# A change to a kernel

A Trainium2 kernel in raw Bass. Each change is traced through the code before it is run; then its result is given, and at the end why.

## The inputs

From the reference program:

~~~python
D_MODEL = 1024
BATCH = 1
SEQ = 512
DEPTH = 4
CHUNK = 64
QBLOCK = 128
ROPE_THETA = 10000.0
NORM_EPS = 1e-6
N_MIXERS = 3
A_HEADS = 8
A_QK_DIM = 64
A_V_DIM = 2 * A_QK_DIM
A_WIDTH = A_HEADS * A_V_DIM
A_QK_WIDTH = A_HEADS * 2 * A_QK_DIM
A_IN = 2 * A_QK_WIDTH + A_WIDTH + A_WIDTH
B_WIDTH = D_MODEL
B_CONV = 31
B_IN = 3 * B_WIDTH
C_HEADS = 8
C_NOPE = 128
C_ROPE = 64
C_QK = C_NOPE + C_ROPE
C_V = 128
C_Q_LORA = 256
C_KV_LORA = 128
C_WIDTH = C_HEADS * C_V
C_IN = C_Q_LORA + C_KV_LORA + C_ROPE + C_WIDTH
N_A = (DEPTH + 2) // 3
N_B = (DEPTH + 1) // 3
N_C = DEPTH // 3
DEPTH_2 = 1
EPS = 1e-6
POOL_WINDOWS = (2, 4, 8, 16)
POOL_WIDTH = D_MODEL
POOL_GROUP = POOL_WIDTH // len(POOL_WINDOWS)
LRU_WIDTH = D_MODEL
LRU_BLOCKS = 16
LRU_BLOCK = LRU_WIDTH // LRU_BLOCKS
CONV_WIDTH = 4
LRU_C = 8.0
SB_HEADS = 8
SB_HEAD_DIM = 128
SB_WIDTH = SB_HEADS * SB_HEAD_DIM
Q_BLOCK = 128
N_BRANCH = 3
IN_COLS = POOL_WIDTH + LRU_WIDTH + 3 * SB_WIDTH + N_BRANCH * D_MODEL
def setup_inputs(seed=0):
    out = dict(first_inputs(seed))
    for name, value in second_inputs(seed + 1).items():
        if name != "x":
            out[name + "_2"] = value
    return out
def setup_inputs(seed=0):
    import zlib
    import numpy as np
    out = dict(_drawn_inputs(seed))
    spreads = {}
    factors = {'a_norm_g': 4.236,
     'a_q_norm_g': 8.0,
     'a_k_norm_g': 8.0,
     'a_sub_norm_g': 8.0,
     'b_norm_g': 8.0,
     'b_b_in': 8.0,
     'b_conv_b': 8.0,
     'b_ln_g': 8.0,
     'b_ln_b': 8.0,
     'c_norm_g': 8.0,
     'c_cq_norm_g': 8.0,
     'c_ckv_norm_g': 8.0,
     'c_q_norm_g': 8.0,
     'c_k_norm_g': 8.0,
     'norm_mix_2': 20.537,
     'b_gate_2': 64.0,
     'b_rg_2': 200.0,
     'b_ig_2': 200.0,
     'q_norm_2': 61.849,
     'k_norm_2': 64.0,
     'norm_ffn_2': 20.483,
     'pool_scale_2': 6.674,
     'conv_b_2': 64.0}
    for name, (base, spread) in spreads.items():
        noise = np.random.default_rng([zlib.crc32(name.encode()), seed]).standard_normal(out[name].shape)
        drawn = base * np.exp(spread * noise) if base else spread * noise
        out[name] = __import__('jax').numpy.asarray(drawn.astype(out[name].dtype))
    for name, factor in factors.items():
        out[name] = (out[name] * factor).astype(out[name].dtype)
    return out
~~~

## The kernel

This version passes the check below. Parts that the changes do not touch are left out, as marked.

~~~python
import math
from contextlib import ExitStack
import numpy as np
import concourse.bass as bass
from concourse import mybir
F32 = mybir.dt.float32
F32R = mybir.dt.float32r
BF16 = mybir.dt.bfloat16
ACT = mybir.ActivationFunctionType
ALU = mybir.AluOpType
AX_X = mybir.AxisListType.X
P = 128
SEQ = 512
DM = 1024
DC = DM // P
QT = SEQ // P
HEADS = 8
TPB = 16
EPS = 1e-6
DFF = 2816
FC = DFF // P
CONV = 31
PE_TAPS = 7
LCONV = 4
WINDOWS = (2, 4, 8, 16)
MASKED = -2.0 ** 127
BLOCKS_HEADS = 2 * HEADS
BLOCKS_OUT = DC * DC // TPB
BLOCKS_CONV = 3 * DC * DC // TPB
BLOCKS_LATENT = 2 + 2 * (HEADS // 2)
BLOCKS_BRANCH = DC
BLOCKS_LRU = 3 * DC // 2
BLOCKS_UP = FC
BLOCKS_DOWN = 12
N_BLOCKS = (2 * (BLOCKS_HEADS + BLOCKS_OUT) + BLOCKS_CONV + BLOCKS_OUT + BLOCKS_LATENT + BLOCKS_OUT
            + BLOCKS_HEADS + BLOCKS_BRANCH + BLOCKS_LRU + BLOCKS_BRANCH + BLOCKS_OUT + BLOCKS_UP + BLOCKS_DOWN)
VECS = [
# ... lines 38 to 44 left out
VEC_AT = {}
for _n, _c in VECS:
    VEC_AT[_n] = (sum(c for _, c in VECS[:[n for n, _ in VECS].index(_n)]), _c)
N_VEC = sum(c for _, c in VECS)
TABLES = [("cos", SEQ), ("sin", SEQ), ("ident", P), ("mean128", P), ("mean64", P), ("turn", P),
          ("mask_chunk", P), ("mask_causal", P), ("inv_count", 4 * 16)]
TABLE_AT = {}
for _n, _c in TABLES:
    TABLE_AT[_n] = (sum(c for _, c in TABLES[:[n for n, _ in TABLES].index(_n)]), _c)
N_TABLE = sum(c for _, c in TABLES)
def build(nc: bass.Bass, w_stream, x_in, vec_in, table_in, w_pool_in, w_lru_in, out):
    with ExitStack() as ctx:
        sems = {}
        def S(name):
            if name not in sems:
                sems[name] = ctx.enter_context(nc.semaphore(name.replace(".", "_")))
            return sems[name]
        top = [(nc.sbuf_base + 31) // 32 * 32]
        def at(name, shape, dt=F32, offset=None):
            size = int(np.prod(shape[1:])) * (2 if dt == BF16 else 4)
            size = (size + 31) // 32 * 32
            if offset is None:
                offset = top[0]
                top[0] += size
            return nc.alloc_sbuf_tensor_at(name, list(shape), dt, offset=offset)
# ... lines 70 to 91 left out
        def V(name, c=0, n=1):
            a = VEC_AT[name][0] + c
            return vec[:, a:a + n] if isinstance(a, int) else vec[:, bass.ds(a, n)]
        def T(name):
            a, n = TABLE_AT[name]
            return tab[:, a:a + n]
# ... lines 98 to 100 left out
            def __init__(self, prefix, start=work):
                self.prefix, self.at = prefix, start
            def __call__(self, name, shape, dt=F32):
                size = int(np.prod(shape[1:])) * 4
                t = at(f"{self.prefix}_{name}", shape, dt, self.at)
                self.at += (size + 31) // 32 * 32
                assert self.at <= work_end, (self.prefix, name, self.at - work_end)
                return t
        def attention_area(kind, ai=0):
            A = Area(f"{kind}{ai}")
            b = {"y_hi": A("y_hi", [P, DC, SEQ], F32R), "y_lo": A("y_lo", [P, DC, SEQ], F32R)}
            if kind == "S":
                b["pool"] = A("pool", [P, DC, SEQ])
            names = ["qn", "kn", "sq_q", "sq_k", "q", "k", "v_t", "v", "out"]
            if kind == "A":
                names += ["rot1", "rot2", "gate", "sq_o"]
            if kind == "C":
                names += ["gate", "qrn", "q_rope", "k_rope"]
                b["sq_r"], b["rot2"], b["rot1"] = sq_x[0], sq_x[1], sq_sum
                b["cq_hi"], b["cq_lo"] = A("cq_hi", [P, 2, SEQ], F32R), A("cq_lo", [P, 2, SEQ], F32R)
                b["ckv_hi"], b["ckv_lo"] = A("ckv_hi", [P, SEQ], F32R), A("ckv_lo", [P, SEQ], F32R)
            factors = ["q", "k"] + (["q_rope", "k_rope"] if kind == "C" else [])
            for s in names:
                if s in factors:
                    b[s + "_lo"] = at(f"{kind}{ai}_{s}_lo", [P, SEQ], F32R, A.at)
                    b[s] = A(s, [P, SEQ])
                    b[s + "_hi"] = A(s + "_hi", [P, SEQ], F32R)
                else:
                    b[s] = A(s, [P, SEQ])
            b["root_q"], b["root_k"], b["root_o"], b["root_r"] = b["q"], b["k"], b["out"], b.get("rot2")
            n_p = {"A": 4, "C": 2, "S": 5}[kind]
            b["p"] = [A(f"p{i}", [P, SEQ - P if kind == "C" and i == 0 else SEQ]) for i in range(n_p)]
            b["w"] = A("w", [P, 1280])
            b["wt"] = A("wt", [P, 1280])
            b["neg_max"] = A("neg_max", [P, 8])
            b["sums"] = A("sums", [P, 8])
            b["rsum"] = A("rsum", [P, 8])
            b["gq"], b["gk"] = A("gq", [P, 2]), A("gk", [P, 2])
            if kind == "C":
                b["turn_q"], b["turn_k"] = V("a0_lq", 0, P), V("a0_lk", 0, P)
            if kind == "A":
                b["turn_q"], b["turn_k"] = A("turn_q", [P, P])[:], A("turn_k", [P, P])[:]
                b["sub_g"] = A("sub_g", [P, 1])
                b["lam"] = A("lam", [P, 8])
                b["lprod"] = A("lprod", [P, P])
# ... lines 146 to 150 left out
        B = {"y_hi": b_area("y_hi", [P, DC, SEQ], F32R), "y_lo": b_area("y_lo", [P, DC, SEQ], F32R),
# ... lines 152 to 161 left out
        M = {"lru_hi": s_area("lru_hi", [P, DC, SEQ], F32R), "lru_lo": s_area("lru_lo", [P, DC, SEQ], F32R),
# ... lines 163 to 170 left out
        F = {"hi": f_area("hi", [P, FC, SEQ], F32R), "lo": f_area("lo", [P, FC, SEQ], F32R),
             "up": f_area("up", [P, SEQ])}
        PB = ctx.enter_context(nc.psum_tensor("proj", [P, 4, SEQ], F32))
        AX = ctx.enter_context(nc.psum_tensor("aux", [P, 4, SEQ], F32))
# ... lines 175 to 189 left out
        N_OF = [(t + 1) * P for t in range(QT)]
        W_AT = [0, 128, 384, 768]
        WT_AT = [0, 512, 896, 1152]
        WT_COPY = [(0, 512), (512, 384), (896, 384)]
        class Steps:
            def __init__(self, eng, sem):
                self.eng, self.sem, self.base, self.n = eng, sem, 0, 0
            def __call__(self, ins):
                self.n += 1
                ins.then_inc(self.sem, 1)
                self.eng.wait_ge(self.sem, self.base + self.n)
            def behind(self, ins):
                self.n += 1
                ins.then_inc(self.sem, 1)
                self.eng.wait_ge(self.sem, self.base + self.n - 1)
            def all(self):
                self.eng.wait_ge(self.sem, self.base + self.n)
            def enter(self, i, per):
                self.saved, self.per = self.base + self.n, per
                self.base, self.n = self.saved + i * per, 0
            def leave(self, turns):
                assert self.n == self.per, (self.n, self.per)
                self.base, self.n = self.saved + turns * self.per, 0
# ... lines 213 to 215 left out
            def load(n, slot):
                sp.dma_start(w_raw[slot][:], w_stream[bass.ds(n, 1)].rearrange("a p f -> p (a f)"))\
                    .then_inc(S(f"raw_landed{slot}"), 16)
# ... lines 219 to 235 left out
            def split(slot, n, first):
                pool.wait_ge(S(f"raw_landed{slot}"), 16 * n + 16)
                for half in range(2):
                    tiles = slice(half * TPB // 2, (half + 1) * TPB // 2)
                    raw = w_raw[slot][:, tiles.start * P:tiles.stop * P]
                    hi, lo = (w[slot][:, tiles, :].rearrange("p t c -> p (t c)") for w in (w_hi, w_lo))
                    if not first:
                        pool.wait_ge(S(f"w_used{slot}"), 2 * n - 1 + half)
                        pool.sem_inc(S("halves_begun"), 1)
                    pool.tensor_scalar(hi, raw, 1.0, 0.0, ALU.mult, ALU.add).then_inc(S(f"w_rounded{slot}"), 1)
                    pool.wait_ge(S(f"w_rounded{slot}"), 2 * n + 1 + half)
                    pool.tensor_tensor(lo, raw, hi.bitcast(F32), ALU.subtract).then_inc(S(f"w_split{slot}"), 1)
# ... lines 248 to 255 left out
        def _(pe):
            def bank(b, n_used):
                if not (isinstance(n_used, int) and n_used == 0):
                    pe.wait_ge(S(f"bank_drained{b}"), n_used)
            def block_split(slot, n, half=1):
                pe.wait_ge(S(f"w_split{slot}"), 2 * n + 1 + half)
# ... lines 262 to 276 left out
            def h_ready(r):
                return lambda kc: pe.wait_ge(S("h_lo"), DC * r + kc + 1)
            def statistics(r):
                if r == 0:
                    pe.wait_ge(S("tab_landed"), 16)
                    pe.wait_ge(S("consts"), 3)
                pe.wait_ge(S("x_sum"), DC * (r + 1))
                pe.matmul(AX[:, 3, :], mean128, sq_sum[:], start=True, stop=True).then_inc(S("x_summed"), 1)
# ... lines 285 to 294 left out
                def product(out_ap, q, k, part, start):
                    for i_, (l, r_) in enumerate((("_hi", "_hi"), ("_lo", "_hi"), ("_hi", "_lo"))):
                        pe.matmul(out_ap, b[q + l][part, rows], b[k + r_][part, 0:N], start=(start and i_ == 0), stop=False)
# ... lines 298 to 311 left out
            def mix(kind, b, n, cur):
                pe.wait_ge(S("wt_copied"), 3 * n)
                if cur:
                    pe.wait_ge(S("k_ready"), n + 1)
                for kb in range(QT):
                    N = (QT - kb) * P
                    mm = pe.matmul(AX[:, 3, kb * P:SEQ], b["v"][:, kb * P:(kb + 1) * P],
                                   b["wt"][:, WT_AT[kb]:WT_AT[kb] + N], start=(kb == 0), stop=(kb == QT - 1))
                mm.then_inc(S("mixed"), 1)
            def out_sum(b, na):
                pe.wait_ge(S("o_squared"), na)
                pe.matmul(AX[:, 1, :], mean128, b["sq_o"][:], start=True, stop=True).then_inc(S("o_summed"), 1)
            def head(kind, b, n, na, wn, un, cur, prev, e=0, pair=None, r=None):
                first_h = h_ready(r) if r is not None else None
                if cur:
# ... lines 327 to 358 left out
                if cur:
# ... lines 360 to 369 left out
                    sums_of = mean64 if kind == "A" else mean128
                    pe.matmul(AX[:, 0, :], sums_of, b["sq_q"][:], start=True, stop=True).then_inc(S("q_summed"), 1)
                    if kind == "A":
                        pe.matmul(AX[:, 1, :], b["turn_q"], b["qn"][:], start=True, stop=True).then_inc(S("q_turned"), 1)
                    if kind == "C" and e == 0:
                        pe.wait_ge(S("qr_squared"), pair + 1)
                        pe.matmul(AX[:, 1, :], mean64, b["sq_r"][:], start=True, stop=True).then_inc(S("qr_summed"), 1)
                        pe.matmul(AX[:, 2, :], b["turn_q"], b["qrn"][:], start=True, stop=True).then_inc(S("qr_turned"), 1)
                    if kind == "C":
                        bank(2, un[2])
# ... lines 380 to 388 left out
                    if kind == "A":
                        pe.matmul(AX[:, 2, :], mean64, b["sq_k"][:], start=True, stop=True).then_inc(S("k_summed"), 1)
                        pe.matmul(AX[:, 3, :], b["turn_k"], b["kn"][:], start=True, stop=True).then_inc(S("k_turned"), 1)
                    else:
                        pe.matmul(AX[:, 3, :], mean128, b["sq_k"][:], start=True, stop=True).then_inc(S("k_summed"), 1)
                if cur:
                    bank(3, un[3])
# ... lines 396 to 398 left out
                    def last_tile(kcs):
                        mm = tile(PB[:, 3, :], 1, j0, *h, kcs, k1=7, frees=(0 if kind == "C" and e == 1 and kcs[0] == 0 else None))
                        if kcs[-1] == 7:
                            mm.then_inc(S("bank_ready3"), 1)
                    if not prev:
                        last_tile(K8)
                    else:
                        last_tile(K8[:5])
                        if late:
                            pe.wait_ge(S("qr_ready"), pair + 1)
                        turn_weights(kind, b, n, cur, (0, 1))
                        last_tile(K8[5:6])
# ... lines 411 to 414 left out
                    else:
                        pe.wait_ge(S("q_ready"), n + 1)
                    for j in range(QT):
                        mm = pe.transpose(AX[:, 0, j * P:(j + 1) * P], b["v_t"][:, j * P:(j + 1) * P], ident)
# ... lines 419 to 427 left out
            def turn_weights(kind, b, n, cur, groups):
                pe.wait_ge(S("weights"), 4 * n)
                frees = {"A": ["q_ready", "q_ready", "k_ready"], "C": ["q_ready", None, None], "S": ["q_ready", None, None]}[kind]
                for j in groups:
                    kbs = ((0,), (1,), (2, 3))[j]
                    if cur and frees[j]:
                        pe.wait_ge(S(frees[j]), n + 1)
                    for kb in kbs:
                        for t in range(kb, QT):
                            a = WT_AT[kb] - WT_COPY[j][0] + (t - kb) * P
                            mm = pe.transpose(AX[:, j, a:a + P], b["w"][:, W_AT[t] + kb * P:W_AT[t] + (kb + 1) * P], ident)
                    mm.then_inc(S("turned"), 1)
            def project_out(w0, u, y, y_wait, last_head=None, given=2):
                early = K8[:7] if last_head else []
# ... lines 442 to 472 left out
                    def pair_body(p, r_, first):
                        for e in range(2):
                            un = [u0[0] + 2 * p + e, u0[1] + 3 * p + (2 if e else 0), u0[2] + 2 * p + e, u0[3] + 2 * p + e]
                            head(kind, b, n0 + 2 * p + e, 0, w0 + p, un, True, not (first and e == 0), e, p, r_ if e == 0 else None)
# ... lines 477 to 498 left out
            def y_of(b, n_last):
                hi_lo = (lambda kc: b["y_hi"][:, kc, :], lambda kc: b["y_lo"][:, kc, :])
                return hi_lo, lambda kc: pe.wait_ge(S("y_lo"), n_last - HEADS + kc + 1)
            def attention_layer(kind, phase, b, r):
                last = heads(kind, phase, b, r)
                y, y_wait = y_of(b, HEAD0[phase] + HEADS)
                project_out(*plan[phase + "o"], y, y_wait, last, given=1)
# ... lines 506 to 552 left out
            pe.matmul(AX[:, 0, :], mean128, b["sq_q"][:], start=True, stop=False)
            pe.matmul(AX[:, 0, :], mean128, b["sq_k"][:], start=False, stop=True).then_inc(S("cin_summed"), 1)
            pe.wait_ge(S("cin_squared"), 3)
            pe.matmul(AX[:, 1, :], mean128, b["v"][:], start=True, stop=True).then_inc(S("cin_summed"), 1)
            pe.wait_ge(S("cin_squared"), 4)
            pe.matmul(AX[:, 2, :], mean64, b["sq_r"][:], start=True, stop=True).then_inc(S("cin_summed"), 1)
            pe.wait_ge(S("rstd_ready"), 3)
            pe.matmul(AX[:, 3, :], b["turn_k"], b["k"][:], start=True, stop=True).then_inc(S("cin_summed"), 1)
# ... lines 561 to 649 left out
        def _(act):
            step = Steps(act, S("scalar_step"))
            LOG_EXP = "natural_log_exp_and_others"
            act.preload_act_table_set(LOG_EXP)
            def inverse_root(y, squared, means, scale, event):
                step(act.activation(y, means, ACT.Ln, bias=eps[:], scale=scale))
                step(act.activation(y, y, ACT.Exp, scale=-0.5))
                act.activation(squared, y, ACT.Square).then_inc(S(event), 1)
            def prepare(r, norm, u=None):
                for m in range(DC):
                    if u is None:
                        act.wait_ge(S(f"x_landed{m // 4}"), 16)
                    else:
                        act.wait_ge(S(f"bank_drained{m % 4}"), u[m % 4] + m // 4 + 1)
                    act.activation(h_hi[:, m, :], x[:, m, :], ACT.Copy, scale=V(norm, m)).then_inc(S("h_hi"), 1)
                    if m >= 2:
                        act.wait_ge(S("x_sum"), DC * r + m - 1)
# ... lines 667 to 670 left out
            def head(kind, b, n, na, un, cur, prev, idx=None, e=0, pair=None):
# ... lines 672 to 692 left out
                def final_exp(t):
                    N = N_OF[t]
                    act.wait_ge(S("log_w"), 4 * na - 4 + t + 1)
                    act.activation(b["w"][:, W_AT[t]:W_AT[t] + N], b["p"][2 + t % 2][:, 0:N], ACT.Exp)\
                        .then_inc(S("weights"), 1)
                if cur:
                    act.wait_ge(S("bank_drained0"), un[0] + 1)
                    act.activation(b["sq_q"][:], b["qn"][:], ACT.Square).then_inc(S("q_squared"), 1)
                    if kind == "C" and e == 0:
                        act.wait_ge(S("bank_drained1"), un[1] + 1)
                        act.activation(b["sq_r"][:], b["qrn"][:], ACT.Square).then_inc(S("qr_squared"), 1)
                if prev:
                    for t in (0, 1):
# ... lines 706 to 709 left out
                if cur:
                    act.wait_ge(S("bank_drained1"), un[1] + (2 if kind == "C" and e == 0 else 1))
                    act.activation(b["sq_k"][:], b["kn"][:], ACT.Square).then_inc(S("k_squared"), 1)
                if prev:
                    for t in (2, 3):
# ... lines 715 to 718 left out
                if cur:
                    act.wait_ge(S("q_summed"), n + 1)
                    inverse_root(b["sq_q"][:], b["root_q"][:], AX[:, 0, :], 1.0, "q_rs")
                    if kind == "C" and e == 0:
                        act.wait_ge(S("qr_summed"), pair + 1)
                        inverse_root(b["sq_r"][:], b["root_r"][:], AX[:, 1, :], 1.0, "qr_rs")
                    act.wait_ge(S("k_summed"), n + 1)
                    k_sums = AX[:, 2, :] if kind == "A" else AX[:, 3, :]
                    inverse_root(b["sq_k"][:], b["root_k"][:], k_sums, 1.0, "k_rs")
                    if kind == "C" and e == 0:
                        act.wait_ge(S("qr_ready"), pair + 1)
                        act.activation(b["q_rope_hi"][:], b["q_rope"][:], ACT.Copy).then_inc(S("qr_hi"), 1)
                    act.wait_ge(S("q_ready"), n + 1)
                    act.activation(b["q_hi"][:], b["q"][:], ACT.Copy).then_inc(S("q_hi"), 1)
                if prev:
                    for j, (a, size) in enumerate(WT_COPY):
                        act.wait_ge(S("turned"), 3 * n - 3 + j + 1)
                        act.activation(b["wt"][:, a:a + size], AX[:, j, 0:size], ACT.Copy).then_inc(S("wt_copied"), 1)
                if cur:
                    act.wait_ge(S("k_ready"), n + 1)
                    act.activation(b["k_hi"][:], b["k"][:], ACT.Copy).then_inc(S("k_hi"), 1)
                if prev:
# ... lines 741 to 757 left out
                if cur and kind != "S":
                    act.wait_ge(S("bank_drained3"), un[3] + 1)
                    act.activation(b["gate"][:], b["gate"][:], ACT.Silu).then_inc(S("gate_act"), 1)
                    act.preload_act_table_set(LOG_EXP)
            def heads(kind, phase, b):
# ... lines 763 to 765 left out
                    def pair_body(p, first, per=None):
                        for e in range(2):
                            un = [u0[0] + 2 * p + e, u0[1] + 3 * p + (2 if e else 0), u0[2] + 2 * p + e, u0[3] + 2 * p + e]
                            head(kind, b, n0 + 2 * p + e, 0, un, True, not (first and e == 0), 2 * p + e - 1, e, p)
# ... lines 770 to 784 left out
            def lambda_exp(b, r):
                act.wait_ge(S("lam_dots"), r)
                act.activation(b["lam"][:, 2:4], b["lam"][:, 0:2], ACT.Exp).then_inc(S("lam_exp"), 1)
# ... lines 788 to 811 left out
            act.wait_ge(S("mean_summed"), 1)
            act.activation(B["mean"][:], AX[:, 0, :], ACT.Copy, scale=P / DM).then_inc(S("b_mean"), 1)
            act.preload_act_table_set(LOG_EXP)
            for c in range(DC):
# ... lines 816 to 819 left out
            act.wait_ge(S("b_summed"), DC)
            inverse_root(B["rs_v"][:], B["gn"][:], AX[:, 1, :], P / DM, "b_rs")
            for s_ in range(DC + 1):
                if s_ < DC:
                    act.wait_ge(S("b_normed"), s_ + 1)
                    act.activation(B["an" if s_ % 2 else "act"][:], B["conv"][:, s_, :], ACT.Silu,
                                   scale=V("b_ln_g", s_), bias=V("b_ln_b", s_)).then_inc(S("b_act"), 1)
                if s_ >= 1:
                    act.wait_ge(S("b_y"), s_)
                    act.activation(B["y_hi"][:, s_ - 1, :], B["conv"][:, s_ - 1, :], ACT.Copy).then_inc(S("b_y_hi"), 1)
            prepare(2, "c_norm", plan["Bo"][1])
            b, u0 = area["C", 0], plan["Ci"][1]
            for k, (sq, src) in enumerate([("sq_q", "qn"), ("sq_k", "kn"), ("v", "q"), ("sq_r", "k")]):
                act.wait_ge(S(f"bank_drained{k}"), u0[k] + 1)
                act.activation(b[sq][:], b[src][:], ACT.Square).then_inc(S("cin_squared"), 1)
            for j, (buf, root, scale) in enumerate([("sq_q", "out", 0.5), ("v", "v_t", 1.0), ("sq_r", "root_r", 1.0)]):
                act.wait_ge(S("cin_summed"), j + 1)
                inverse_root(b[buf][:], b[root][:], AX[:, j, :], scale, "cin_rs")
            act.wait_ge(S("k_rope"), 1)
            act.activation(b["k_rope_hi"][:], b["k_rope"][:], ACT.Copy).then_inc(S("kr_hi"), 1)
            for j, (dst, src) in enumerate([(b["cq_hi"][:, 0, :], "qn"), (b["cq_hi"][:, 1, :], "kn"), (b["ckv_hi"][:], "q")]):
                act.wait_ge(S("cin_val"), j + 1)
                act.activation(dst, b[src][:], ACT.Copy).then_inc(S("cin_hi"), 1)
            heads("C", "C", b)
            prepare(3, "a1_norm", plan["Co"][1])
            lambda_exp(area["A", 1], 2)
            heads("A", "A1", area["A", 1])
            prepare(4, "s_norm", plan["A1o"][1])
            step(act.activation(sp_u[:], V("s_lambda", 0, DC), ACT.Abs))
            act.activation(sp_u[:], sp_u[:], ACT.Exp, scale=-1.0).then_inc(S("lambda_exp"), 1)
            b = area["S", 0]
            heads("S", "S", b)
# ... lines 852 to 863 left out
            def load_lru(c, par):
                act.dma_start(M["w_lru"][par][:], w_lru_in[bass.ds(c, 1)].rearrange("a p g j -> p (a g) j"))\
                    .then_inc(S(f"lru_w_landed{par}"), 16)
            act.wait_ge(S("decay_ready"), 1)
            u0 = plan["S2b"][1]
            with act.Fori(0, 2) as i:
                step.enter(i, 8)
                for c in range(4):
# ... lines 872 to 874 left out
                    act.wait_ge(S(f"bank_drained{(k + 1) % 4}"), u0[(k + 1) % 4] + 3 * i + (k + 1) // 4 + 1)
                    act.activation(M["gate"][0][:], M["gate"][0][:], ACT.Sigmoid, bias=V("s_bgate", ch)).then_inc(S("s_gate"), 1)
                    act.wait_ge(S("lru_gates"), ch + 1)
                    step(act.activation(sq_x[0][:], AX[:, 0, :], ACT.Sigmoid, bias=V("s_brg", ch)))
# ... lines 879 to 882 left out
                    act.wait_ge(S("lru_q"), ch + 1)
                    act.activation(sq_x[0][:], M["gate"][1][:], ACT.Sqrt).then_inc(S("lru_m"), 1)
                    act.wait_ge(S("lru_h"), ch + 1)
                    act.activation(M["lru_hi"][:, ch, :], M["u"][:, LCONV - 1:], ACT.Copy).then_inc(S("lru_hi"), 1)
# ... lines 887 to 906 left out
        def _(v):
            step = Steps(v, S("vector_step"))
            TT, STT, TS = v.tensor_tensor, v.scalar_tensor_tensor, v.tensor_scalar
            def evacuate(b_, n_used, dst, scaled=True):
                v.wait_ge(S(f"bank_ready{b_}"), n_used + 1)
                ins = TT(dst, PB[:, b_, :], rstd[:], ALU.mult) if scaled else v.tensor_copy(dst, PB[:, b_, :])
                ins.then_inc(S(f"bank_drained{b_}"), 1)
            def constants():
                v.wait_ge(S("tab_landed"), 16)
                v.tensor_copy(ident_b[:], ident).then_inc(S("consts"), 1)
                v.tensor_copy(mask_chunk[:], T("mask_chunk")).then_inc(S("consts"), 1)
                v.tensor_copy(mask_causal[:], T("mask_causal")).then_inc(S("consts"), 1)
            def prepare(r, norm, u=None):
# ... lines 920 to 925 left out
                        TT(x[:, m, :], PB[:, m % 4, :], x[:, m, :], ALU.add).then_inc(S(f"bank_drained{m % 4}"), 1)
                    v.wait_ge(S("h_hi"), DC * r + m + 1)
                    STT(h_lo[:, m, :], x[:, m, :], V(norm, m), h_hi[:, m, :].bitcast(F32), ALU.mult, ALU.subtract)\
                        .then_inc(S("h_lo"), 1)
                    v.wait_ge(S("x_squared"), DC * r + m + 1)
                    if m == 0:
                        v.tensor_copy(sq_sum[:], sq_x[0][:]).then_inc(S("x_sum"), 1)
                    else:
                        v.wait_ge(S("x_sum"), DC * r + m)
                        TT(sq_sum[:], sq_sum[:], sq_x[m % 2][:], ALU.add).then_inc(S("x_sum"), 1)
                if r == 0:
                    constants()
                v.wait_ge(S("rstd_first"), r + 1)
                newton(rstd[:], sq_x[0][:], AX[:, 3, :], P / DM)
                TS(rstd[:], rstd[:], -0.5, None, ALU.mult).then_inc(S("rstd_ready"), 1)
            def rope(b, xn, g, turned, rs, dst, event, count):
                step(STT(b["rot1"][:], xn, g, cos, ALU.mult, ALU.mult))
                step(TT(b["rot2"][:], turned, sin, ALU.mult))
                step(TT(b["rot1"][:], b["rot1"][:], b["rot2"][:], ALU.add))
                TT(dst, b["rot1"][:], rs, ALU.mult).then_inc(S(event), 1)
                v.wait_ge(S(event), count)
            def newton(y, squared, means, scale=1.0, count=None):
                if scale != 1.0:
                    step(TS(y_mean[:], means, scale, None, ALU.mult))
                    means = y_mean[:]
                step(STT(squared, means, EPS, squared, ALU.add, ALU.mult))
                step(STT(y, squared, -3.0, y, ALU.add, ALU.mult))
            def head(kind, b, n, na, un, cur, prev, idx=None, e=0, pair=None, i=None):
                def row_max(t):
                    v.wait_ge(S("scores"), 4 * n - 4 + t + 1)
                    if kind == "A":
                        src, dst = AX[:, 2 * (t % 2):2 * (t % 2) + 2, 0:N_OF[t]], b["neg_max"][:, 2 * t:2 * t + 2]
                    else:
                        src, dst = AX[:, t, 0:N_OF[t]], b["neg_max"][:, 2 * t:2 * t + 1]
                    v.tensor_reduce(dst, src, AX_X, ALU.max, negate=True).then_inc(S("row_max"), 1)
                def weights(t):
                    N = N_OF[t]
                    w = b["w"][:, W_AT[t]:W_AT[t] + N]
                    v.wait_ge(S("scores_out"), 4 * n - 4 + t + 1)
                    if kind == "A":
                        p0, p1 = b["p"][2 * (t % 2)][:, 0:N], b["p"][2 * (t % 2) + 1][:, 0:N]
                        step(v.reciprocal(b["rsum"][:, 2 * t:2 * t + 2], b["sums"][:, 2 * t:2 * t + 2]))
                        step(TS(p1, p1, b["rsum"][:, 2 * t + 1:2 * t + 2], b["lam"][:, 4:5], ALU.mult, ALU.mult))
                        STT(w, p0, b["rsum"][:, 2 * t:2 * t + 1], p1, ALU.mult, ALU.add).then_inc(S("weights"), 1)
                    else:
                        step(v.reciprocal(b["rsum"][:, 2 * t:2 * t + 1], b["sums"][:, 2 * t:2 * t + 1]))
                        TS(w, b["p"][t % 2][:, 0:N], b["rsum"][:, 2 * t:2 * t + 1], None, ALU.mult).then_inc(S("weights"), 1)
                def stick(t):
                    N = N_OF[t]
                    z = AX[:, t, 0:N]
                    l, r_, c = (b["p"][j][:, 0:N] for j in (t % 2, 2 + t % 2, 4))
                    v.wait_ge(S("log1p"), 4 * na - 4 + t + 1)
                    step(STT(r_, z, 0.0, l, ALU.max, ALU.add))
                    rev = r_[:, ::-1]
                    step(v.tensor_tensor_scan(c[:, ::-1], rev, rev, 0.0, ALU.add, ALU.max))
                    TT(r_, z, c, ALU.subtract).then_inc(S("log_w"), 1)
# ... lines 982 to 993 left out
                        row_max(1)
                        weights(0)
                        weights(1)
                if cur:
                    evacuate(1, un[1] + (1 if kind == "C" and e == 0 else 0), b["kn"][:], kind != "C")
                if prev:
                    if kind == "S":
                        stick(2)
                        stick(3)
                    else:
                        row_max(2)
                        row_max(3)
                        weights(2)
                        weights(3)
                if cur:
                    v.wait_ge(S("q_rs"), n + 1)
                    newton(b["sq_q"][:], b["root_q"][:], AX[:, 0, :])
                    if kind == "A":
                        v.wait_ge(S("q_turned"), na + 1)
                        rope(b, b["qn"][:], b["gq"][:, 0:1], AX[:, 1, :], b["sq_q"][:], b["q"][:], "q_ready", n + 1)
                    else:
                        STT(b["q"][:], b["qn"][:], b["gq"][:, 0:1], b["sq_q"][:], ALU.mult, ALU.mult).then_inc(S("q_ready"), 1)
                    if kind == "C" and e == 0:
                        v.wait_ge(S("qr_rs"), pair + 1)
                        v.wait_ge(S("qr_turned"), pair + 1)
                        newton(b["sq_r"][:], b["root_r"][:], AX[:, 1, :])
                        rope(b, b["qrn"][:], b["gq"][:, 1:2], AX[:, 2, :], b["sq_r"][:], b["q_rope"][:], "qr_ready", pair + 1)
                    evacuate(2, un[2], b["v_t"][:], kind != "C")
                    v.wait_ge(S("k_rs"), n + 1)
                    newton(b["sq_k"][:], b["root_k"][:], AX[:, 2 if kind == "A" else 3, :])
                    if kind == "A":
                        v.wait_ge(S("k_turned"), na + 1)
                        rope(b, b["kn"][:], b["gk"][:, 0:1], AX[:, 3, :], b["sq_k"][:], b["k"][:], "k_ready", n + 1)
                    else:
                        STT(b["k"][:], b["kn"][:], b["gk"][:, 0:1], b["sq_k"][:], ALU.mult, ALU.mult)\
                            .then_inc(S("k_ready"), 1)
                    if kind == "C" and e == 0:
                        v.wait_ge(S("qr_hi"), pair + 1)
                        TT(b["q_rope_lo"][:], b["q_rope"][:], b["q_rope_hi"][:].bitcast(F32), ALU.subtract).then_inc(S("qr_lo"), 1)
                    v.wait_ge(S("q_hi"), n + 1)
                    TT(b["q_lo"][:], b["q"][:], b["q_hi"][:].bitcast(F32), ALU.subtract).then_inc(S("q_lo"), 1)
                    v.wait_ge(S("k_hi"), n + 1)
                    TT(b["k_lo"][:], b["k"][:], b["k_hi"][:].bitcast(F32), ALU.subtract).then_inc(S("k_lo"), 1)
                if prev:
                    if kind == "A":
                        v.wait_ge(S("o_rs"), na)
                        newton(b["sq_o"][:], b["root_o"][:], AX[:, 1, :])
                        TT(b["out"][:], AX[:, 3, :], b["sq_o"][:], ALU.mult).then_inc(S("out_free"), 1)
                        v.wait_ge(S("out_free"), na + b["layer"] + 1)
                        v.wait_ge(S("gate_act"), n)
                        STT(b["out"][:], b["out"][:], b["sub_g"][:], b["gate"][:], ALU.mult, ALU.mult).then_inc(S("out"), 1)
                    if kind == "C":
                        v.wait_ge(S("mixed"), n)
                        v.wait_ge(S("gate_act"), n)
                        TT(b["out"][:], AX[:, 3, :], b["gate"][:], ALU.mult).then_inc(S("out"), 1)
                    if kind == "S":
                        v.wait_ge(S("y_hi"), n)
# ... lines 1051 to 1063 left out
                    def pair_body(p, first):
                        for e in range(2):
                            un = [u0[0] + 2 * p + e, u0[1] + 3 * p + (2 if e else 0), u0[2] + 2 * p + e, u0[3] + 2 * p + e]
                            head(kind, b, n0 + 2 * p + e, 0, un, True, not (first and e == 0), 2 * p + e - 1, e, p)
# ... lines 1068 to 1166 left out
            prepare(2, "c_norm", plan["Bo"][1])
            b, u0 = area["C", 0], plan["Ci"][1]
            step(TS(b["gq"][:, 0:1], V("c_qn_g"), -0.5 * 192 ** -0.5, None, ALU.mult))
            step(TS(b["gq"][:, 1:2], V("c_qr_g"), -0.5 * 192 ** -0.5, None, ALU.mult))
            step(TS(b["gk"][:, 0:1], V("c_kn_g"), -0.5, None, ALU.mult))
            step(TS(b["gk"][:, 1:2], V("c_kr_g"), -0.5, None, ALU.mult))
            step(TS(b["turn_q"], turn, b["gq"][:, 1:2], None, ALU.mult))
            step(TS(b["turn_k"], turn, b["gk"][:, 1:2], None, ALU.mult))
            v.wait_ge(S("rstd_ready"), 3)
            for k, dst in enumerate(["qn", "kn", "q", "k"]):
                evacuate(k, u0[k], b[dst][:])
            for j, (buf, g, rs) in enumerate([("qn", V("c_cq_g", 0), "sq_q"), ("kn", V("c_cq_g", 1), "sq_q"),
                                              ("q", V("c_ckv_g"), "v")]):
                v.wait_ge(S("cin_rs"), (1, 1, 2)[j])
                if j != 1:
                    newton(b[rs][:], b["v_t" if j else "out"][:], AX[:, j // 2, :], (0.5, None, 1.0)[j])
                    step(TS(b[rs][:], b[rs][:], -0.5, None, ALU.mult))
                STT(b[buf][:], b[buf][:], g, b[rs][:], ALU.mult, ALU.mult).then_inc(S("cin_val"), 1)
            v.wait_ge(S("cin_rs"), 3)
            v.wait_ge(S("cin_summed"), 4)
            newton(b["sq_r"][:], b["root_r"][:], AX[:, 2, :])
            rope(b, b["k"][:], b["gk"][:, 1:2], AX[:, 3, :], b["sq_r"][:], b["k_rope"][:], "k_rope", 1)
            v.wait_ge(S("kr_hi"), 1)
            TT(b["k_rope_lo"][:], b["k_rope"][:], b["k_rope_hi"][:].bitcast(F32), ALU.subtract).then_inc(S("kr_lo"), 1)
            for j, (src, hi, lo) in enumerate([("qn", b["cq_hi"][:, 0, :], b["cq_lo"][:, 0, :]),
                                               ("kn", b["cq_hi"][:, 1, :], b["cq_lo"][:, 1, :]),
                                               ("q", b["ckv_hi"][:], b["ckv_lo"][:])]):
                v.wait_ge(S("cin_hi"), j + 1)
                TT(lo, b[src][:], hi.bitcast(F32), ALU.subtract).then_inc(S("cin_lo"), 1)
            heads("C", "C", b)
            prepare(3, "a1_norm", plan["Co"][1])
            differential(area["A", 1], 1, 3)
            v.wait_ge(S("rstd_ready"), 4)
            heads("A", "A1", area["A", 1])
            prepare(4, "s_norm", plan["A1o"][1])
            b = area["S", 0]
            step(TS(b["gq"][:, 0:1], V("s_qg"), -0.5 * P ** -0.5, None, ALU.mult))
            step(TS(b["gk"][:, 0:1], V("s_kg"), -0.5, None, ALU.mult))
            recurrence_decay()
# ... lines 1206 to 1209 left out
            for g, w in enumerate(WINDOWS):
# ... lines 1211 to 1231 left out
                for j in range(2):
                    m = 2 * g + j
                    v.wait_ge(S("s_gate"), m + 1)
                    v.wait_ge(S(f"bank_ready{2 * j + 1}"), u0[2 * j + 1] + g + 1)
                    TT(merged[:, m, :], PB[:, 2 * j + 1, :], M["gate"][j][:], ALU.mult).then_inc(S(f"bank_drained{2 * j + 1}"), 1)
            step(v.memset(M["u"][:, 0:LCONV - 1], 0.0))
            u0 = plan["S2b"][1]
            with v.Fori(0, 2) as i:
                step.enter(i, 4 * 7)
                for c in range(4):
# ... lines 1242 to 1264 left out
                    v.wait_ge(S(f"bank_ready{(k + 2) % 4}"), used(k + 2) + 1)
                    TT(gate, PB[:, (k + 2) % 4, :], gate, ALU.mult).then_inc(S(f"bank_drained{(k + 2) % 4}"), 1)
                    v.wait_ge(S(f"bank_drained{(k + 2) % 4}"), used(k + 2) + 1)
                    step(TT(merged[:, ch, :], merged[:, ch, :], gate, ALU.add))
            step.leave(2)
            u0 = plan["S4"][1]
            with v.Fori(0, 4) as i:
                for j in range(2):
                    evacuate(2 * j, u0[2 * j] + i, M["gate"][j][:])
                for j in range(2):
                    m = 2 * i + j
                    v.wait_ge(S("s_gate"), 16 + m + 1)
                    v.wait_ge(S(f"bank_ready{2 * j + 1}"), u0[2 * j + 1] + i + 1)
                    TT(M["gate"][j][:], PB[:, 2 * j + 1, :], M["gate"][j][:], ALU.mult).then_inc(S(f"bank_drained{2 * j + 1}"), 1)
                    v.wait_ge(S(f"bank_drained{2 * j + 1}"), u0[2 * j + 1] + i + 1)
                    TT(merged[:, m, :], merged[:, m, :], M["gate"][j][:], ALU.add).then_inc(S("m_val"), 1)
                for j in range(2):
                    m = 2 * i + j
# ... lines 1283 to 1306 left out
def kernel(**inputs):
# ... lines 1308 to 1312 left out
    def column(w, m):
        for kc in range(w.shape[0] // P):
            tiles.append(w[kc * P:(kc + 1) * P, m * P:(m + 1) * P])
    def columns(w, at):
        column(w[:, at:at + P], 0)
    def pad(count):
        tiles.extend([np.zeros((P, P), f32)] * count)
    def whole(w):
        for m in range(w.shape[1] // P):
            column(w, m)
    def differential(j):
        for head in range(HEADS):
            for part in range(4):
                column(n["a_w_in"][j], part * HEADS + head)
        whole(n["a_w_out"][j])
# ... lines 1328 to 1336 left out
    rope = w[:, 3 * P:3 * P + 64]
# ... lines 1338 to 1375 left out
    def put(name, a):
        at, count = VEC_AT[name]
        vec[:, at:at + count] = a
    def chunks(a):
        return a.reshape(-1, P).T
    def twice(a):
        return np.concatenate([a, a])[:, None]
# ... lines 1383 to 1414 left out
    def put_table(name, a):
        at, count = TABLE_AT[name]
        table[:, at:at + count] = a
# ... lines 1418 to 1444 left out
    for name, a in [("w_stream", w_stream), ("x_in", x), ("vec_in", vec), ("table_in", table),
                    ("w_pool_in", w_pool), ("w_lru_in", w_lru)]:
        arrays[name] = np.ascontiguousarray(a)
        args.append(nc.dram_tensor(name, a.shape, F32, kind="ExternalInput").ap())
    args.append(nc.dram_tensor("out", (P, DC, SEQ), F32, kind="ExternalOutput").ap())
# ... lines 1450 to 1453 left out
~~~

## The check

Each version is built for the chip and then run in the instruction-level simulator with its race detector on. The run must end, and the outputs must be finite and agree with the reference within bounds. A version can fail by a data race, a semaphore race, a deadlock, NaN or inf, wrong values, a read of memory that it has not written, or a refusal by the build. The simulator fills memory that was never written with NaN and refuses most reads of bytes that still belong to an earlier tile.

## Change 1, to the kernel above

~~~diff
--- before.py
+++ after.py
@@ -127,7 +127,7 @@
                     b[s + "_hi"] = A(s + "_hi", [P, SEQ], F32R)
                 else:
                     b[s] = A(s, [P, SEQ])
-            b["root_q"], b["root_k"], b["root_o"], b["root_r"] = b["q"], b["k"], b["out"], b.get("rot2")
+            b["root_q"], b["root_k"], b["root_o"], b["root_r"] = b["q"], b["k"], b["out"], b.get("v_t")
             n_p = {"A": 4, "C": 2, "S": 5}[kind]
             b["p"] = [A(f"p{i}", [P, SEQ - P if kind == "C" and i == 0 else SEQ]) for i in range(n_p)]
             b["w"] = A("w", [P, 1280])
@@ -832,7 +832,7 @@
             for k, (sq, src) in enumerate([("sq_q", "qn"), ("sq_k", "kn"), ("v", "q"), ("sq_r", "k")]):
                 act.wait_ge(S(f"bank_drained{k}"), u0[k] + 1)
                 act.activation(b[sq][:], b[src][:], ACT.Square).then_inc(S("cin_squared"), 1)
-            for j, (buf, root, scale) in enumerate([("sq_q", "out", 0.5), ("v", "v_t", 1.0), ("sq_r", "root_r", 1.0)]):
+            for j, (buf, root, scale) in enumerate([("sq_q", "out", 0.5), ("v", "gate", 1.0), ("sq_r", "root_r", 1.0)]):
                 act.wait_ge(S("cin_summed"), j + 1)
                 inverse_root(b[buf][:], b[root][:], AX[:, j, :], scale, "cin_rs")
             act.wait_ge(S("k_rope"), 1)
@@ -938,10 +938,12 @@
                 v.wait_ge(S("rstd_first"), r + 1)
                 newton(rstd[:], sq_x[0][:], AX[:, 3, :], P / DM)
                 TS(rstd[:], rstd[:], -0.5, None, ALU.mult).then_inc(S("rstd_ready"), 1)
-            def rope(b, xn, g, turned, rs, dst, event, count):
+            def rope(b, xn, g, turned, rs, root, means, dst, event, count, rs_event, rs_count):
                 step(STT(b["rot1"][:], xn, g, cos, ALU.mult, ALU.mult))
                 step(TT(b["rot2"][:], turned, sin, ALU.mult))
                 step(TT(b["rot1"][:], b["rot1"][:], b["rot2"][:], ALU.add))
+                v.wait_ge(S(rs_event), rs_count)
+                newton(rs, root, means)
                 TT(dst, b["rot1"][:], rs, ALU.mult).then_inc(S(event), 1)
                 v.wait_ge(S(event), count)
             def newton(y, squared, means, scale=1.0, count=None):
@@ -1006,25 +1008,26 @@
                         weights(2)
                         weights(3)
                 if cur:
-                    v.wait_ge(S("q_rs"), n + 1)
-                    newton(b["sq_q"][:], b["root_q"][:], AX[:, 0, :])
                     if kind == "A":
                         v.wait_ge(S("q_turned"), na + 1)
-                        rope(b, b["qn"][:], b["gq"][:, 0:1], AX[:, 1, :], b["sq_q"][:], b["q"][:], "q_ready", n + 1)
-                    else:
+                        rope(b, b["qn"][:], b["gq"][:, 0:1], AX[:, 1, :], b["sq_q"][:], b["root_q"][:], AX[:, 0, :],
+                             b["q"][:], "q_ready", n + 1, "q_rs", n + 1)
+                    else:
+                        v.wait_ge(S("q_rs"), n + 1)
+                        newton(b["sq_q"][:], b["root_q"][:], AX[:, 0, :])
                         STT(b["q"][:], b["qn"][:], b["gq"][:, 0:1], b["sq_q"][:], ALU.mult, ALU.mult).then_inc(S("q_ready"), 1)
                     if kind == "C" and e == 0:
-                        v.wait_ge(S("qr_rs"), pair + 1)
                         v.wait_ge(S("qr_turned"), pair + 1)
-                        newton(b["sq_r"][:], b["root_r"][:], AX[:, 1, :])
-                        rope(b, b["qrn"][:], b["gq"][:, 1:2], AX[:, 2, :], b["sq_r"][:], b["q_rope"][:], "qr_ready", pair + 1)
+                        rope(b, b["qrn"][:], b["gq"][:, 1:2], AX[:, 2, :], b["sq_r"][:], b["root_r"][:], AX[:, 1, :],
+                             b["q_rope"][:], "qr_ready", pair + 1, "qr_rs", pair + 1)
                     evacuate(2, un[2], b["v_t"][:], kind != "C")
-                    v.wait_ge(S("k_rs"), n + 1)
-                    newton(b["sq_k"][:], b["root_k"][:], AX[:, 2 if kind == "A" else 3, :])
                     if kind == "A":
                         v.wait_ge(S("k_turned"), na + 1)
-                        rope(b, b["kn"][:], b["gk"][:, 0:1], AX[:, 3, :], b["sq_k"][:], b["k"][:], "k_ready", n + 1)
-                    else:
+                        rope(b, b["kn"][:], b["gk"][:, 0:1], AX[:, 3, :], b["sq_k"][:], b["root_k"][:], AX[:, 2, :],
+                             b["k"][:], "k_ready", n + 1, "k_rs", n + 1)
+                    else:
+                        v.wait_ge(S("k_rs"), n + 1)
+                        newton(b["sq_k"][:], b["root_k"][:], AX[:, 3, :])
                         STT(b["k"][:], b["kn"][:], b["gk"][:, 0:1], b["sq_k"][:], ALU.mult, ALU.mult)\
                             .then_inc(S("k_ready"), 1)
                     if kind == "C" and e == 0:
@@ -1179,13 +1182,13 @@
                                               ("q", V("c_ckv_g"), "v")]):
                 v.wait_ge(S("cin_rs"), (1, 1, 2)[j])
                 if j != 1:
-                    newton(b[rs][:], b["v_t" if j else "out"][:], AX[:, j // 2, :], (0.5, None, 1.0)[j])
+                    newton(b[rs][:], b["gate" if j else "out"][:], AX[:, j // 2, :], (0.5, None, 1.0)[j])
                     step(TS(b[rs][:], b[rs][:], -0.5, None, ALU.mult))
                 STT(b[buf][:], b[buf][:], g, b[rs][:], ALU.mult, ALU.mult).then_inc(S("cin_val"), 1)
             v.wait_ge(S("cin_rs"), 3)
             v.wait_ge(S("cin_summed"), 4)
-            newton(b["sq_r"][:], b["root_r"][:], AX[:, 2, :])
-            rope(b, b["k"][:], b["gk"][:, 1:2], AX[:, 3, :], b["sq_r"][:], b["k_rope"][:], "k_rope", 1)
+            rope(b, b["k"][:], b["gk"][:, 1:2], AX[:, 3, :], b["sq_r"][:], b["root_r"][:], AX[:, 2, :],
+                 b["k_rope"][:], "k_rope", 1, "cin_rs", 3)
             v.wait_ge(S("kr_hi"), 1)
             TT(b["k_rope_lo"][:], b["k_rope"][:], b["k_rope_hi"][:].bitcast(F32), ALU.subtract).then_inc(S("kr_lo"), 1)
             for j, (src, hi, lo) in enumerate([("qn", b["cq_hi"][:, 0, :], b["cq_lo"][:, 0, :]),
~~~

### Trace

1. The hunks, in order.
 - `attention_area`: `root_r` becomes `b.get("v_t")` instead of `rot2`. For C that moves it from `sq_x[1]` to `v_t`.
 - ACT latent prologue: the `("v", ...)` entry takes its root buffer from `gate`, not `v_t`. AX bank 1 and `cin_rs` stay.
 - DVE `rope`: gains `root, means, rs_event, rs_count`, and runs wait plus `newton` after the three rot1/rot2 steps.
 - DVE `head`: for A, `q_rs` and `k_rs` waits and Newton move inside `rope`. For C with e == 0, `qr_rs` and its Newton move likewise.
 - DVE latent prologue: `newton` for j = 2 reads `gate`. The k_rope Newton moves into `rope` with `"cin_rs", 3`.

2. Why `root_r` moves. For C, `rot2` is `sq_x[1]`, and `rope` now runs `TT(b["rot2"][:], turned, sin)` before `newton(rs, root, means)`. With the old alias that step would overwrite ACT's squared root. With `v_t`, rot1 = `sq_sum`, rot2 = `sq_x[1]`, rs = `sq_x[0]` and root = `v_t` are four distinct buffers. The internal clash is gone.

3. Does any reader still need `v_t` when ACT writes it as `root_r`? ACT writes it in C heads with e == 0, after `act.wait_ge(S("qr_summed"), pair + 1)`. The reader is PE: `pe.transpose(AX[:, 0, ...], b["v_t"]...)`, whose opening lines are partly left out. One printed branch before it is `else: pe.wait_ge(S("q_ready"), n + 1)`, which waits for the current head's q. DVE overwrites `v_t` by `evacuate(2, un[2], b["v_t"])` later in the same head, after that event, so the transposes likely concern the current head's value.
 Pair 1, e = 0 (third C head): the transposes of the second head precede, on PE, the matmul that increments `qr_summed` to 2. The Trainium skill states in its TensorE page that matmuls start and complete in program order. ACT's write at `qr_summed` >= 2 therefore follows those reads. Pair 3 is the same with 4. For pair 0 no earlier head exists.

4. Is the second writer of `v_t` ordered? DVE's evacuation in the same e = 0 head follows `rope`, which waited for `qr_rs` at pair + 1 (ACT's Square complete). Newton is `step(STT(squared, ...))`, then `step(STT(y, squared, ...))`; each step waits for completion. So the root is fully consumed before `evacuate(2)` writes. In the other direction, ACT's next e = 0 write must follow the e = 1 head's evacuation. PE's transposes need that evacuation's data, and the bank 2 wait that carries this is in left-out lines that the change does not alter. Given it, `qr_summed` carries the order to ACT.

5. Latent prologue, `gate`. C's `names` include `"gate"`, shape [P, SEQ] F32, so the key exists and has its own space. ACT's `inverse_root(b["v"], b["gate"], AX[:, 1, :], 1.0, "cin_rs")` writes it before any read. DVE waits for `cin_rs` at 2 before reading the pair. For j = 2, `b["gate" if j else "out"]` picks gate and `AX[:, j // 2, :]` picks bank 1, matching ACT. For j = 0 it is `out` and bank 0, unchanged.
 Could the gate bytes belong to live layer B data? Layouts of B are left out, but ACT reaches this after `prepare(2, "c_norm", plan["Bo"][1])`, which follows the drained output projection, so PE's reads of B's y are over. DVE's first gate evacuation comes in a C head, later in its queue than this stepped Newton.

6. `root_r` in the prologue. ACT's third entry now writes `v_t`, which the second entry no longer uses. That pairing explains the gate move: without it ACT could overwrite `v_t` while DVE's j = 2 Newton read it. DVE reads `v_t` after `cin_rs` >= 3. The first head's ACT write comes after `act.wait_ge(S("k_rope"), 1)`, and k_rope is raised after that Newton. Closed by that wait.

7. Does `rope` start with data that only the removed wait covered? For A, the first STT reads `qn`, evacuated by DVE itself. The Trainium skill's VectorE page warns that DRAIN does not make a same-engine read-after-write safe. Previously `q_rs` carried the completion. Now `q_turned` does: its matmul reads `b["qn"]`, follows the `q_summed` matmul that consumes `sq_q`, and ACT's square waited for `bank_drained0` at un[0] + 1. For `qrn`, PE prints `pe.wait_ge(S("qr_squared"), pair + 1)` before `qr_turned`, and that square waited for `bank_drained1`. For `kn`, `k_turned` directly follows the matmul that reads `sq_k`, made after ACT waited for `bank_drained1`. The PE waits for q and k squares are in left-out lines, but the existing matmuls' operands need them.

8. Are there PSUM conflicts from the earlier start? The Trainium skill's PSUM page forbids two engines in one bank and quadrant at once, reads included.
 - A, q: DVE reads AX 1 while ACT may run Ln on AX 0. Newton reads AX 0 only after `q_rs`.
 - A, k: DVE reads AX 3 while ACT reads AX 2; Newton reads AX 2 after `k_rs`.
 - C, q_rope: DVE reads AX 2, ACT may read AX 1. ACT may go on to AX 3 for k sums while DVE runs Newton on AX 1.
 - Prologue: `cin_rs` >= 3 still precedes both reads.
 Distinct banks in each overlap.

9. Can PE overwrite a means bank before the later Newton? `turn_weights` for A waits for `q_ready` (groups 0 and 1) and `k_ready` (group 2). For C, group 0 waits for `q_ready`, and before groups 0 and 1 the e = 0 case prints `if late: pe.wait_ge(S("qr_ready"), pair + 1)`; where `late` is set is left out. Each event is raised by the final TT of `rope` after Newton's reads, so the protection still covers bank 1, and the point of release is unchanged.

10. Aliases of the destination. A's `root_q` is `q`, also the rope's dst. Newton consumes it by completed steps before `TT(dst, b["rot1"][:], rs, ALU.mult)`. The k path is the same. For C, dst is `q_rope` or `k_rope`, disjoint from `v_t`.

11. Do step counts and waits still agree? Old: Newton 2 steps, rope 3, total 5. New: 3 then 2, total 5. `enter`/`leave` constants hold. Could the new wait order block? `q_turned` comes immediately after `q_summed` on PE; `k_turned` immediately after `k_summed`; `qr_turned` immediately after `qr_summed`. None needs a DVE action between the old and new waits. `newton` is defined after `rope` in the same function scope but before any call, so the name resolves.

12. ACT reuse of `sq_x[1]`: `prepare(3)` writes it after ACT waited for `qr_ready`, raised after rot2's stepped read. The S area's `root_r` has no printed use. Sign and scale are unchanged: the same Newton factor multiplies the same rot1, only later.

13. Weighing: no fault was found. The riskiest new access is ACT's write of `v_t` as `root_r` beside PE's transposes of the preceding head. It closes by `act.wait_ge(S("qr_summed"), pair + 1)` with PE's in-order completion. The remaining doubt lies in left-out lines around those transposes. The forecast is a pass.

Verdict before the run: it passes the check (chance of passing: 90 in 100).

### Result

The version passed the check.

## Why change 1 passed

A near version failed with a data race:

~~~text
RaceCondition: Single-core race (core 0)
WRITE(C0_v_t_161) without proper synchronization with prior op WRITE(C0_v_t_161) which is DVE instruction #703, but this WRITE is only synchronized with DVE instructions through #696.
Prior Instruction I-8676 : DVE TensorScalarPtr wait:S[cin_rs]>=2 out=[dt.float32@C0_v_t_161_set:[[512, 128], [1, 512]]] in=[dt.float32@aux_set+512:[[2048, 128], [1, 512]], 0.000001, dt.float32@C0_v_t_161_set:[[512, 128], [1, 512]]] op0=AluOpType.add reverse0=False op1=AluOpType.mult reverse1=False apply_transpose=False is_tensor_scalar_addr=False is_scalar_tensor_tensor=True is_tensor_tensor_scan=False negate_second_output=False  update:S[vector_step]++1
[cut]
~~~

From that version to this one:

~~~diff
--- before.py
+++ after.py
@@ -833,5 +833,5 @@
                 act.wait_ge(S(f"bank_drained{k}"), u0[k] + 1)
                 act.activation(b[sq][:], b[src][:], ACT.Square).then_inc(S("cin_squared"), 1)
-            for j, (buf, root, scale) in enumerate([("sq_q", "out", 0.5), ("v", "v_t", 1.0), ("sq_r", "root_r", 1.0)]):
+            for j, (buf, root, scale) in enumerate([("sq_q", "out", 0.5), ("v", "gate", 1.0), ("sq_r", "root_r", 1.0)]):
                 act.wait_ge(S("cin_summed"), j + 1)
                 inverse_root(b[buf][:], b[root][:], AX[:, j, :], scale, "cin_rs")
@@ -1183,5 +1183,5 @@
                 v.wait_ge(S("cin_rs"), (1, 1, 2)[j])
                 if j != 1:
-                    newton(b[rs][:], b["v_t" if j else "out"][:], AX[:, j // 2, :], (0.5, None, 1.0)[j])
+                    newton(b[rs][:], b["gate" if j else "out"][:], AX[:, j // 2, :], (0.5, None, 1.0)[j])
                     step(TS(b[rs][:], b[rs][:], -0.5, None, ALU.mult))
                 STT(b[buf][:], b[buf][:], g, b[rs][:], ALU.mult, ALU.mult).then_inc(S("cin_val"), 1)
~~~

The easiest place to break is the latent prologue. The change makes `root_r` an alias of `v_t`, and ACT's third `inverse_root` there writes `root_r`. That write waits only for `act.wait_ge(S("cin_summed"), j + 1)`, a PE count of 3. PE's third sum needs `cin_squared` at 4, not DVE's Newton for the second root. In the near version the second root was also `v_t`. DVE's `step(STT(squared, means, EPS, squared, ALU.add, ALU.mult))` rewrote it in place.

The message fits: I-8676 waits for `cin_rs` >= 2, reads `aux_set+512` (AX bank 1) and writes `C0_v_t_161`. The later write is synchronised with DVE only through #696, while that instruction is #703. The later writer is not printed; it is likely the third `inverse_root`'s Square. The deciding rule is in the code and the message: writes by two engines to the same bytes need a wait that connects them.

`("v", "gate", 1.0)` and `b["gate" if j else "out"]` give the second root its own buffer on both engines. Before the change `root_r` was `rot2`, which is `sq_x[1]`, so the two roots never met. In the heads, `qr_rs` orders ACT's root before Newton, and Newton's steps complete before `evacuate(2, ...)` rewrites `v_t`.

The trace in hindsight. Step 6 decided it: it saw that without the `gate` move ACT could overwrite `v_t` during DVE's Newton, and the near run shows a race at that DVE instruction. One sentence of step 9 is false: it says that each event is raised by the final TT of `rope`, but for C `q_ready` is raised by the `STT` into `b["q"]`. That `STT` also follows its Newton, so the conclusion stands. Step 3 (the head's transposes), step 4 (the wait carrying the earlier evacuation to PE), step 5 (B's layout), step 7 (PE's waits for the squares) and step 9 (where `late` is set) rested on left-out lines. The pass shows no race there in the simulator; it settles nothing about the chip, which was not run.

To carry over. When a scratch name is re-aliased to a buffer, list every use of both names, one-off prologues included, and check that each new write waits for the other engine's last in-place access.
